# A change to a kernel

A Trainium2 kernel in raw Bass. Each change is traced through the code before it is run; then its result is given, and at the end why.

## The inputs

From the reference program:

~~~python
D_MODEL = 1024
BATCH = 1
SEQ = 256
DEPTH = 2
DEC_BATCH = 8
DEC_SEQ = 4
PAST_LEN = 1024
PAGE_SIZE = 128
N_HEADS = 16
N_KV_HEADS = 4
HEAD_DIM = D_MODEL // N_HEADS
Q_PER_KV = N_HEADS // N_KV_HEADS
IDX_HEADS = 16
IDX_DIM = 64
TOPK_MAX = 256
Q_BLOCK = 128
ATTN_SCALE = HEAD_DIM ** -0.5
INDEX_SCALE = (IDX_HEADS ** -0.5) * (IDX_DIM ** -0.5)
Q_COLS = N_HEADS * HEAD_DIM
KV_COLS = N_KV_HEADS * HEAD_DIM
QI_COLS = IDX_HEADS * IDX_DIM
IN_SPLITS = (Q_COLS, KV_COLS, KV_COLS, QI_COLS, IDX_DIM, IDX_HEADS)
IN_COLS = Q_COLS + 2 * KV_COLS + QI_COLS + IDX_DIM + IDX_HEADS
SSM_GROUP = 16
SSM_GROUPS = D_MODEL // SSM_GROUP
SSM_STATE = 64
DT_MIN = 0.001
DT_MAX = 0.1
D_FF = 2816
N_EXPERTS = 8
TOP_K_EXPERTS = 2
D_FF_EXPERT = 2816
N_ATTN_LAYERS = (DEPTH + 1) // 2
N_SSM_LAYERS = DEPTH // 2
RMS_EPS = 1e-6
kernel_name = "dsa_s5_hybrid_decode_step"
~~~

The reference program's inputs, by name, type and shape:

~~~text
x_prompt: float32 [1, 256, 1024]
x_sample: float32 [8, 4, 1024]
cache_k: float32 [1, 80, 128, 4, 64]
cache_v: float32 [1, 80, 128, 4, 64]
cache_kidx: float32 [1, 80, 128, 64]
state_s5_re: float32 [1, 8, 64, 64]
state_s5_im: float32 [1, 8, 64, 64]
page_table: int32 [8, 8]
attn_norm_g: float32 [1, 1024]
attn_w_in: float32 [1, 1024, 2640]
attn_g_q: float32 [1, 64]
attn_g_k: float32 [1, 64]
attn_g_kidx: float32 [1, 64]
attn_w_o: float32 [1, 1024, 1024]
dense_norm_g: float32 [1, 1024]
dense_w_gate: float32 [1, 1024, 2816]
dense_w_up: float32 [1, 1024, 2816]
dense_w_down: float32 [1, 2816, 1024]
s5_norm_g: float32 [1, 1024]
s5_w_in: float32 [1, 1024, 1024]
s5_a_re: float32 [1, 64, 64]
s5_a_im: float32 [1, 64, 64]
s5_log_dt: float32 [1, 64]
s5_b_re: float32 [1, 64, 64, 16]
s5_b_im: float32 [1, 64, 64, 16]
s5_c_re: float32 [1, 64, 16, 64]
s5_c_im: float32 [1, 64, 16, 64]
s5_d: float32 [1, 1024]
s5_w_glu: float32 [1, 1024, 2048]
moe_norm_g: float32 [1, 1024]
moe_w_router: float32 [1, 1024, 8]
moe_b_router: float32 [1, 8]
moe_w_gate: float32 [1, 8, 1024, 2816]
moe_w_up: float32 [1, 8, 1024, 2816]
moe_w_down: float32 [1, 8, 2816, 1024]
~~~

## The kernel

This version passes the check below. Parts that the changes do not touch are left out, as marked.

~~~python
import math
import numpy as np
import concourse.bass as bass
from concourse import mybir
P = 128
F32, BF16, I32 = mybir.dt.float32, mybir.dt.bfloat16, mybir.dt.int32
ALU, ACT, AX = mybir.AluOpType, mybir.ActivationFunctionType, mybir.AxisListType
D, KD = 1024, 8
TP, NB, TS = 256, 8, 4
NS = NB * TS
T = TP + NS
BLK = [(0, 128), (128, 128), (256, NS)]
NPG, PG = 8, 128
PAST = NPG * PG
NKEY = PAST + NS
POOL = 80
H, G, HD = 16, 4, 64
TOPK_P, TOPK_S = 64, 256
IDX_SCALE = (16 ** -0.5) * (64 ** -0.5)
ATT_SCALE = HD ** -0.5
FF, NF = 2816, 22
NE = 8
SJ = 32
L = 128
EPS = 1e-6
NEG, GONE = -1.0e30, -3.0e38
CAP = 128
ROUNDS = 3
CH, UNIT, RING = 1024, 3072, 6
U_IN, U_WO, U_GU, U_DN, U_S5 = 0, 7, 10, 25, 33
U_PRE = 41
MSLOTS = 11
KV_SLOTS = {1: (4, 5, 0), 2: (1, 2, 3)}
CQI, CKI, CQ, CK, CV = 0, 8, 9, 17, 19
ACT_STORES = 12
SCATTER_BANKS = (2, 3, 4, 7)
Y_BANKS = (0, 1, 2, 3, 4, 7)
def layout(parts):
    at, n = {}, 0
    for name, size in parts:
        at[name] = (n, size)
        n += size
    return at, n
CONST, NCONST = layout([("ident", 128), ("ones", 128), ("pair", 128), ("iota", 128), ("before", 128),
                        ("nc01", 512), ("wsel", 128), ("nmask", 32)])
CONSTB, NCONSTB = layout([("negid", 128), ("rows", 512)])
PARAM, NPARAM = layout([("g0", 8), ("g1", 8), ("g2", 8), ("g3", 8), ("gq", 1), ("dskip", 8), ("gk", 64),
                        ("gki", 64), ("br", 8), ("are", 32), ("aim", 32), ("ldt", 32), ("wr", 64)])
S5P, NS5P = layout([("bre", 512), ("bim", 512), ("s0", 512)])
A_CONST = 0
A_CONSTB = A_CONST + NCONST
A_PARAM = A_CONSTB + NCONSTB // 2
A_X = A_PARAM + NPARAM
A_XN = A_X + KD * T
A_RS = A_XN + KD * T
A_SP = A_RS + T
N_SP = 40 * SJ
A_PH = A_SP + N_SP
B_QI = A_PH
B_QIB = B_QI + KD * TP
B_KI = B_QIB + NB * 64
B_Q = B_KI + T
B_QB = B_Q + KD * T
B_KT = B_QB + NB * 64
B_KN = B_KT + 2 * T
B_VN = B_KN + 768
B_KIN = B_VN + 768
B_ST = B_KIN + 432
B_KV = B_ST + 128
B_PB = B_KV + 8192
N_PB = 4448
B_SC = B_PB + N_PB
B_SEL = B_SC + NKEY
B_SCP = B_SEL + NKEY // 2
B_SELP = B_SCP + 512
B_END = B_SELP + 256
D_H = A_PH
D_SG = D_H + NF * T
D_CS = D_SG + 2 * T
D_TMP = D_CS + 2 * SJ * L
D_END = D_TMP + SJ * L
S_CT = D_CS + 2 * SJ * L
S_BT = S_CT + 3 * SJ * 32
S_XS = S_BT + 2 * KD * 128
S_S5P = S_XS + 2 * SJ * 32
S_END = S_S5P + NS5P
S_U = A_PH
S_AB = S_U + KD * T
S_G = S_AB + 1024
S_GS = S_G + 512
S_PO = S_GS + 512
S_Z = S_PO + 1024
S_NB = S_Z + 256
assert S_NB + 1024 <= D_CS
M_XN = A_PH
M_RT = M_XN + 3 * D
N_RT = 640
M_S = M_RT + N_RT
M_SG = M_S + 3 * CAP
M_ST = M_SG + 3 * CAP
M_XG = M_ST + T
M_SI = M_XG + KD * CAP
M_HE = M_SI + 2 * CAP
M_YN = M_HE + 2 * CAP
M_RING = M_YN + D
M_END = M_RING + (MSLOTS - RING) * UNIT
A_END = max(B_END, D_END, S_END, M_END)
def build(nc, dr):
    arena = nc.alloc_sbuf_tensor("arena", [P, A_END], F32)
    ring = nc.alloc_sbuf_tensor("ring", [P, RING, UNIT], F32)
    pages = nc.alloc_sbuf_tensor("pages", [1, NB * NPG], I32)
    counts = nc.alloc_sbuf_tensor("counts", [1, 1], I32)
    ps = nc.alloc_psum_tensor("ps", [P, 8, 512], F32)
    def v(off, *dims):
        n = math.prod(dims)
        a = arena[:, off:off + n]
        if len(dims) == 1:
            return a
        names = "abcdef"[:len(dims)]
        return a.rearrange(f"p ({' '.join(names)}) -> p {' '.join(names)}", **dict(zip(names, dims)))
    def vb(off, *dims):
        n = math.prod(dims)
        a = arena[:, off:off + n // 2].bitcast(BF16)
        if len(dims) == 1:
            return a
        names = "abcdef"[:len(dims)]
        return a.rearrange(f"p ({' '.join(names)}) -> p {' '.join(names)}", **dict(zip(names, dims)))
    def const(name):
        o, n = CONST[name]
        return arena[:, A_CONST + o:A_CONST + o + n]
    def param(name):
        o, n = PARAM[name]
        return arena[:, A_PARAM + o:A_PARAM + o + n]
    def constb(name):
        o, n = CONSTB[name]
        return vb(A_CONSTB, NCONSTB)[:, o:o + n]
    ident, ones, pairsum, iota, before = (const(x) for x in ("ident", "ones", "pair", "iota", "before"))
# ... lines 138 to 143 left out
    x, xn, rstd = v(A_X, KD, T), v(A_XN, KD, T), v(A_RS, T)
    qi, qib = v(B_QI, KD, TP), v(B_QIB, NB, 2, 8, TS)
    kit, q, qb = v(B_KI, T), v(B_Q, KD, T), v(B_QB, NB, 2, 2, G, TS)
    kt = v(B_KT, 2, T)
# ... lines 148 to 156 left out
    sel = vb(B_SEL, NKEY)
    scp = v(B_SCP, 2, TP)
    selp = vb(B_SELP, 2, TP)
    hT, sg = v(D_H, NF, T), v(D_SG, 2, T)
    cs = v(D_CS, 2, SJ, L)
    ct = v(S_CT, 3, SJ, 32)
    bt = v(S_BT, 2, KD, 128)
    xs = v(S_XS, 2, SJ, NS)
    u = v(S_U, KD, T)
    nbre = v(S_S5P + S5P["bre"][0], SJ, 16)
# ... lines 167 to 174 left out
    def po_v(i, which):
        return v(S_PO + (i % 2) * 512 + which * 256, 2, L)
    def sp_(i, n=1):
        return v(A_SP + SJ * i, n * SJ)
    (DT, LR, LI, MAG, KK, RED, SINT, COST, ABR, ABI, DEN, FR, FI, T1, T2, T3, T4, T5) = range(18)
    PWR, CARRY, LASTG, FIN, EPSC = 18, 20, 22, 24, 26
    def ringc(n, part):
        return ring[:, n % RING, part * CH:(part + 1) * CH].rearrange("p (k m) -> p k m", k=KD)
    def past_keys(b):
        if b // 2 in (0, 3):
            return v(B_KV + (b % 2) * 4096, 2, PAST)
        return ring[:, KV_SLOTS[b // 2][2 * (b % 2)], 0:2 * PAST].rearrange("p (a k) -> p a k", a=2)
    def past_values(b, j):
        if b // 2 in (0, 3):
            return v(B_KV + (b % 2) * 4096 + 2048 + j * 256, 256)
        slots = KV_SLOTS[b // 2]
        if b % 2 == 0:
            return ring[:, slots[1], j * 256:(j + 1) * 256]
        return ring[:, slots[j // 4], 2048 + (j % 4) * 256:2304 + (j % 4) * 256]
    names = """const xin pages ld0 ld1 ld2 ld3 ld4 ld5 moe_in0 moe_in1 moe_in2 moe_in3 moe_in4 moe_in5 moe_in6 moe_in7
        moe_in8 moe_in9 moe_in10 unit sq ss rt xn bias qi_mm qi_ev z_bd ki_mm ki_ev ki_rt kin ki_tr ki_tc
        kidx idx relu wrep wr_mm wsel sc_mm sc sel q_mm q_ev q_sq q_ss q_rt q_st q_n qb kv_mm kv_ev kv_rt
        kv_v kn kt_mm kt pi_mm pi_relu pi_acc selp pl_mm pl_mx pl_e pl_n pt_mm pt_c po_mm po k_in0 k_in1
        k_in2 k_in3 v_in0 v_in1 v_in2 v_in3 sl_mm sl_mx sl_e sl_n st_mm st_c so_mm so wo_mm wo gu_mm gsil h
        dn_mm dn s5p s5c s5a s5b tab u_mm u bd bt_mm bt ctn bu_mm pin gin gs po_out y_mm zin z last carry xs hs
        ys_mm zs_in zs gl_mm gsg glu xt_mm xnat rl_mm route pos_mm rexp cnt mS mSt mStc mg_mm mxg mgu msil
        mh my msc_mm macc moe_end fin_mm fin_c out dve act""".split()
    S = {n: nc.alloc_semaphore(n) for n in names}
    def moe_slot(s):
        return ring[:, s, :] if s < RING else v(M_RING + (s - RING) * UNIT, UNIT)
    block = nc.Block()
    block.__enter__()
    def page(eng, b, j):
        i = b * NPG + j
        return eng.value_load(pages[0:1, i:i + 1], min_val=0, max_val=POOL - 1)
    def kv_place_free(eng, bp):
        if bp == 0:
            eng.wait_ge(S["idx"], 4)
        elif bp == 1:
            eng.wait_ge(S["unit"], 7)
        elif bp == 3:
            eng.wait_ge(S["so_mm"], 1)
    def expert_loads(eng, odd):
        def load(s, m):
            eng.dma_start(moe_slot(s), dr["wmoe"][bass.ds(m, 1)].rearrange("a p c -> p (a c)")
                          ).then_inc(S[f"moe_in{s}"], 16)
# ... lines 221 to 247 left out
        def load_unit(n):
            if n >= RING:
                sp.wait_ge(S["unit"], n - RING + 1)
            sp.dma_start(ring[:, n % RING, :], dr["wpre"][n]).then_inc(S[f"ld{n % RING}"], 16)
# ... lines 252 to 272 left out
        for i, (t0, nt) in enumerate(BLK):
# ... lines 274 to 278 left out
    def _(pe):
        mm = nc.tensor.matmul
        def unit_in(n):
            pe.wait_ge(S[f"ld{n % RING}"], 16 * (n // RING + 1))
        def norm_sums(i):
            pe.wait_ge(S["sq"], i + 1)
            for k in range(KD):
                m = mm(ps[:, 7, 0:T], ones, xn[:, k, :], start=(k == 0), stop=(k == KD - 1))
            m.then_inc(S["ss"], 1)
        def project(out, chunk, i=None):
            for k in range(KD):
                if i is not None:
                    pe.wait_ge(S["xn"], KD * i + k + 1)
                m = mm(out, chunk[:, k, :], xn[:, k, :], start=(k == 0), stop=(k == KD - 1))
            return m
# ... lines 294 to 305 left out
        for i, (t0, nt) in enumerate(BLK):
# ... lines 307 to 312 left out
        def q_chunk(c):
            n, part = U_IN + (CQ + c) // 3, (CQ + c) % 3
            unit_in(n)
            if c < 4:
                pe.wait_ge(S["qi_ev"], 4 + c + 1)
            else:
                pe.wait_ge(S["q_ev"], c - 3)
            project(ps[:, c % 4, 0:T], ringc(n, part)).then_inc(S["q_mm"], 1)
            if part == 2:
                pe.wait_ge(S["q_mm"], c + 1)
                pe.sem_inc(S["unit"], 1)
        for c in range(3):
            q_chunk(c)
        for i, (t0, nt) in enumerate(BLK):
            pe.wait_ge(S["kin"], 2 * i + 2)
            nc.tensor.transpose(ps[:, 4, t0:t0 + nt], kin[0:nt, i, 0:128], ident[0:nt, 0:nt]).then_inc(S["ki_tr"], 1)
        pe.wait_ge(S["wrep"], 1)
        mm(ps[:, 5, 0:NS], st[0:NS, :], ident[0:NS, 0:NS], start=True, stop=True).then_inc(S["wr_mm"], 1)
        pe.wait_ge(S["kidx"], 16 * NB * NPG)
        pe.wait_ge(S["ki_tc"], 1)
        for bp in range(4):
# ... lines 334 to 340 left out
            for b2 in range(2):
                b = 2 * bp + b2
                w = qib[:, b].rearrange("p r c t -> p (r c t)")
                o = slice(64 * b2, 64 * b2 + 64)
                mm(ps[o, base, :], w, kidx[:, b, 0:512], start=True, stop=True)
                mm(ps[o, base + 1, :], w, kidx[:, b, 512:1024], start=True, stop=True)
                m = mm(ps[o, base + 2, 0:NS], w, kit[:, TP:T], start=True, stop=True)
            m.then_inc(S["idx"], 1)
        pe.wait_ge(S["relu"], 4)
        for part, (c0, nn) in enumerate(((0, 512), (512, 512), (1024, NS))):
# ... lines 351 to 356 left out
        for i, (t0, nt) in enumerate(BLK):
# ... lines 358 to 369 left out
        for hf in range(2):
# ... lines 371 to 374 left out
            for c in range(4):
                m = mm(ps[:, 3 + c, 0:T], pairsum, sqq[:, (4 * hf + c) * T:(4 * hf + c + 1) * T], start=True, stop=True)
            m.then_inc(S["q_ss"], 1)
        pe.wait_ge(S["kn"], 1)
# ... lines 379 to 386 left out
        for qk in range(2):
            nk = 128 * (qk + 1)
            for c in range(8):
                if it >= 3:
                    pe.wait_ge(S["pi_relu"], it - 2)
                for r in range(2):
                    m = mm(ps[:, 2 + 2 * (it % 3) + r, 0:nk], qi[64 * r:64 * r + 64, c, qk * 128:(qk + 1) * 128],
                           kit[64 * r:64 * r + 64, 0:nk], start=True, stop=True)
                m.then_inc(S["pi_mm"], 1)
                it += 1
        groups = [(n, qk) for n in range(4) for qk in range(2)]
        def p_logits(i):
# ... lines 399 to 407 left out
            for g in range(G):
                o = ps[:, 2 * (i % 2) + g // 2, (g % 2) * 256:(g % 2) * 256 + nk]
                mm(o, negid, selp[:, qk, 0:nk], start=True, stop=False)
                m = mm(o, q[64 * r:64 * r + 64, 4 * p + g, qk * 128:(qk + 1) * 128], kt[64 * r:64 * r + 64, p, 0:nk],
                       start=False, stop=True)
            m.then_inc(S["pl_mm"], 1)
        def p_values(i):
# ... lines 415 to 436 left out
        def s_logits(bp):
# ... lines 438 to 448 left out
            for i, (c0, nn) in enumerate(parts):
                mm(ps[:, base + i, 0:nn], rows[0:NS, bp, :], sel[0:NS, c0:c0 + nn], start=True, stop=True)
            for b2 in range(2):
                b = 2 * bp + b2
                for p in range(2):
                    o = slice(64 * b2 + 32 * p, 64 * b2 + 32 * p + 32)
                    w = qb[:, b, p].rearrange("q r g t -> q (r g t)")
                    keys = past_keys(b)
                    for i, (c0, nn) in enumerate(parts):
                        rhs = keys[:, p, c0:c0 + nn] if i < 2 else kt[:, p, TP:T]
                        m = mm(ps[o, base + i, 0:nn], w, rhs, start=False, stop=True, skip_group_check=True)
            m.then_inc(S["sl_mm"], 1)
        def s_values(bp):
# ... lines 462 to 477 left out
            for b2 in range(2):
                for p in range(2):
                    col = 64 * b2 + 32 * p
                    o = ps[:, 3 * (bp % 2) + 2, 128 + col:128 + col + 32]
                    for j in range(9):
                        nk = 128 if j < 8 else NS
                        w = past_values(2 * bp + b2, j)[:, p * 128:(p + 1) * 128] if j < 8 else vn[0:NS, 2, p * 128:(p + 1) * 128]
                        m = mm(o, w, pt[0:nk, j, col:col + 32], start=(j == 0), stop=(j == 8))
            m.then_inc(S["so_mm"], 1)
        for bp in (0, 2):
# ... lines 488 to 492 left out
        pe.wait_ge(S["po"], 8)
        for mch in range(8):
            n, part = U_WO + mch // 3, mch % 3
            unit_in(n)
            if mch >= 4:
                pe.wait_ge(S["wo"], mch - 3)
            project(ps[:, mch % 4, 0:T], ringc(n, part)).then_inc(S["wo_mm"], 1)
            if part == 2 or mch == 7:
                pe.wait_ge(S["wo_mm"], mch + 1)
                pe.sem_inc(S["unit"], 1)
        norm_sums(1)
        for f in range(NF):
            for w in range(2):
                c = 2 * f + w
                n, part = U_GU + c // 3, c % 3
                unit_in(n)
                if f >= 3:
                    pe.wait_ge(S["h"], f - 2)
                m = project(ps[:, 3 * w + f % 3, 0:T], ringc(n, part), 1 if c == 0 else None)
                m.then_inc(S["gu_mm"], 1)
                if part == 2 or c == 2 * NF - 1:
                    pe.wait_ge(S["gu_mm"], c + 1)
                    pe.sem_inc(S["unit"], 1)
        for mch in range(8):
            n = U_DN + mch
            unit_in(n)
            if mch >= 2:
                pe.wait_ge(S["dn"], mch - 1)
            w = ring[:, n % RING, 0:NF * 128].rearrange("p (k m) -> p k m", k=NF)
            for f in range(NF):
                if mch == 0:
                    pe.wait_ge(S["h"], f + 1)
                m = mm(ps[:, 6 + mch % 2, 0:T], w[:, f, :], hT[:, f, :], start=(f == 0), stop=(f == NF - 1))
            m.then_inc(S["dn_mm"], 1)
            pe.wait_ge(S["dn_mm"], mch + 1)
            pe.sem_inc(S["unit"], 1)
        norm_sums(2)
        for mch in range(8):
            n, part = U_S5 + mch // 3, mch % 3
            unit_in(n)
            if mch >= 2:
                pe.wait_ge(S["u"], mch - 1)
            m = project(ps[:, 4 + mch % 2, 0:T], ringc(n, part), 2 if mch == 0 else None)
            m.then_inc(S["u_mm"], 1)
            if part == 2:
                pe.wait_ge(S["u_mm"], mch + 1)
                pe.sem_inc(S["unit"], 1)
        pe.wait_ge(S["bd"], 1)
        for part in range(2):
            if part:
                pe.wait_ge(S["bd"], 2)
            for mch in range(8):
                m = nc.tensor.transpose(ps[:, 2 * part + mch // 4, (mch % 4) * 128:(mch % 4) * 128 + 128],
                                        nbd[:, 4 * mch:4 * mch + 4].rearrange("p a b c -> p (a b c)"), ident)
            m.then_inc(S["bt_mm"], 1)
        pe.wait_ge(S["u"], 8)
        pe.wait_ge(S["bt"], 2)
        pe.wait_ge(S["ctn"], 1)
        def s_in(i):
            bk, j = i // SJ, i % SJ
            mch, qd = j // 4, j % 4
            if i >= 4:
                pe.wait_ge(S["pin"], i - 3)
            if bk == 0 and j % 8 == 0 and j >= 16:
                pe.wait_ge(S["xs"], j // 8 - 1)
            rws = slice(32 * qd, 32 * qd + 32)
            for part in range(2):
                if bk == 0:
                    sq, sm = j // 8, j % 8
                    col = sm * 2 * NS + part * NS
                    mm(ps[:, 6 + sq % 2, col:col + NS], bt[32 * sq:32 * sq + 32, part, sm, :],
                       u[32 * sq:32 * sq + 32, sm, TP:T], start=True, stop=True)
                m = mm(ps[:, i % 4, part * 128:part * 128 + 128], bt[rws, part, mch, :],
                       u[rws, mch, bk * L:(bk + 1) * L], start=True, stop=True)
            m.then_inc(S["bu_mm"], 1)
        def s_out(i):
            j = i % SJ
            mch, qd = i // 4, j % 4
            pe.wait_ge(S["po_out"], i + 1)
            if qd == 0 and mch >= 2:
                pe.wait_ge(S["zin"], mch - 1)
            pa, pb = po_v(i, 0), po_v(i, 1)
            o = ps[32 * qd:32 * qd + 32, 4 + mch % 2, 0:L]
            mm(o, ct[:, 0, j, :], pa[:, 0, :], start=True, stop=False)
            mm(o, ct[:, 2, j, :], pb[:, 1, :], start=False, stop=False)
            mm(o, ct[:, 1, j, :], pa[:, 1, :], start=False, stop=False)
            mm(o, ct[:, 1, j, :], pb[:, 0, :], start=False, stop=True).then_inc(S["y_mm"], 1)
        for i in range(2 * SJ + 5):
            if i < 2 * SJ:
                s_in(i)
            if i >= 5:
                s_out(i - 5)
        pe.wait_ge(S["hs"], 1)
        for mch in range(8):
            for qd in range(4):
                j = 4 * mch + qd
                o = ps[32 * qd:32 * qd + 32, 6, mch * NS:(mch + 1) * NS]
                mm(o, ct[:, 0, j, :], xs[:, 0, j, :], start=True, stop=False)
                m = mm(o, ct[:, 1, j, :], xs[:, 1, j, :], start=False, stop=True)
        m.then_inc(S["ys_mm"], 1)
        pe.wait_ge(S["z"], 16)
        pe.wait_ge(S["zs"], 1)
        for mch in range(8):
            if mch >= 2:
                pe.wait_ge(S["glu"], mch - 1)
            for w in range(2):
                c = 8 + 2 * mch + w
                n, part = U_S5 + c // 3, c % 3
                unit_in(n)
                project(ps[:, 2 * w + mch % 2, 0:T], ringc(n, part)).then_inc(S["gl_mm"], 1)
                if part == 2:
                    pe.wait_ge(S["gl_mm"], 2 * mch + w + 1)
                    pe.sem_inc(S["unit"], 1)
        norm_sums(3)
        pe.wait_ge(S["xn"], 32)
        for i, (t0, nt) in enumerate(BLK):
            for k in range(KD):
                m = mm(ps[0:nt, 6, i * 8:i * 8 + 8], xn[:, k, t0:t0 + nt], wr[:, k, :], start=(k == 0), stop=(k == KD - 1))
        m.then_inc(S["rl_mm"], 1)
        for i, (t0, nt) in enumerate(BLK):
            for hf in range(2):
                b = 2 * i + hf
                if b == 0:
                    pe.wait_ge(S["glu"], 8)
                for k in range(4):
                    m = nc.tensor.transpose(ps[0:nt, b, k * 128:(k + 1) * 128], xn[:, 4 * hf + k, t0:t0 + nt], ident)
                m.then_inc(S["xt_mm"], 1)
        pe.wait_ge(S["route"], 1)
        selm = v(M_RT + 24, 3, 8)
        for i, (t0, nt) in enumerate(BLK):
            for i2 in range(i):
                mm(ps[0:nt, 7, i * 8:i * 8 + 8], ones[:, 0:nt], selm[:, i2, :], start=(i2 == 0), stop=False)
            mm(ps[0:nt, 7, i * 8:i * 8 + 8], before[0:nt, 0:nt], selm[0:nt, i, :], start=(i == 0), stop=True)
        for i, (t0, nt) in enumerate(BLK):
            m = mm(ps[:, 7, 32:40], ones[0:nt, :], selm[0:nt, i, :], start=(i == 0), stop=(i == 2))
        m.then_inc(S["pos_mm"], 1)
        def gather(n):
            pe.wait_ge(S["mS"], n + 1)
            for k in range(KD):
                for i, (t0, nt) in enumerate(BLK):
                    m = mm(ps[:, 5 + k // 4, (k % 4) * 128:(k % 4) * 128 + CAP], xnat[0:nt, i, k * 128:(k + 1) * 128],
                           onehot[0:nt, i, :], start=(i == 0), stop=(i == 2))
                if k % 4 == 3:
                    m.then_inc(S["mg_mm"], 1)
        def expert(n):
            pe.wait_ge(S["mxg"], n * 2 + 2)
            def down(j):
                w = moe_slot(j % MSLOTS)[:, 2 * CH:3 * CH]
                pe.wait_ge(S["mh"], n * NF + (j + 1))
                if j == 0:
                    pe.wait_ge(S["macc"], n * 8 + 7)
                for hf in range(2):
                    m = mm(ps[:, 3 + hf, :], he[:, j % 2, :], w[:, hf * 512:(hf + 1) * 512],
                           start=(j == 0), stop=(j == NF - 1))
                m.then_inc(S["unit"], 1)
# ... lines 648 to 671 left out
            for k in range(KD):
                if k >= 4:
                    pe.wait_ge(S["macc"], n * 8 + (k + 5))
                mm(ps[:, SCATTER_BANKS[k % 4], 0:T], yn[:, k * 128:(k + 1) * 128], gatedT,
                   start=True, stop=True).then_inc(S["msc_mm"], 1)
        gather(0)
        with pe.Fori(0, NE) as n:
# ... lines 679 to 685 left out
        for i, (t0, nt) in enumerate(BLK):
# ... lines 687 to 692 left out
    def _(act):
        a = nc.scalar.activation
        cp = nc.scalar.copy
        eps = sp_(EPSC)[:, 0:1]
        def norm(i):
            a(xn.rearrange("p a b -> p (a b)"), x.rearrange("p a b -> p (a b)"), ACT.Square).then_inc(S["sq"], 1)
            act.wait_ge(S["ss"], i + 1)
            if i:
                act.wait_ge(S["xn"], KD * i)
            a(rstd, ps[:, 7, 0:T], ACT.Sqrt, bias=eps, scale=1.0 / D).then_inc(S["rt"], 1)
# ... lines 703 to 713 left out
        for c in range(8):
            act.wait_ge(S["qi_mm"], c + 1)
            b = ps[:, c % 4, :]
            cp(qi[:, c, :], b[:, 0:TP])
            for r in range(2):
                o = slice(64 * r, 64 * r + 64)
                m = cp(qib[o, :, r, c, :], b[o, TP:T].rearrange("p (b t) -> p b t", b=NB))
            m.then_inc(S["qi_ev"], 1)
        for i, (t0, nt) in enumerate(BLK):
            act.wait_ge(S["ki_mm"], i + 1)
            if i:
                act.wait_ge(S["ki_ev"], i)
            cp(kin[0:nt, i, 0:64], ps[0:nt, 4 + i, 0:64])
            a(kin[0:nt, i, 128:144], ps[0:nt, 4 + i, 64:80], ACT.Copy, scale=IDX_SCALE)
            a(st[0:nt, 16:80], ps[0:nt, 4 + i, 0:64], ACT.Square, accum_out=st[0:nt, i:i + 1]).then_inc(S["ki_ev"], 1)
        act.wait_ge(S["ki_ev"], 3)
        a(st[:, 4:7], st[:, 0:3], ACT.Sqrt, bias=eps, scale=1.0 / HD).then_inc(S["ki_rt"], 1)
        for c in range(3):
            act.wait_ge(S["q_mm"], c + 1)
            cp(q[:, c, :], ps[:, c % 4, 0:T]).then_inc(S["q_ev"], 1)
        act.wait_ge(S["ki_tr"], 3)
        cp(kit, ps[:, 4, 0:T]).then_inc(S["ki_tc"], 1)
        for bp in range(4):
            act.wait_ge(S["idx"], bp + 1)
# ... lines 738 to 740 left out
        for c in range(3, 8):
            act.wait_ge(S["q_mm"], c + 1)
            cp(q[:, c, :], ps[:, c % 4, 0:T]).then_inc(S["q_ev"], 1)
        for i, (t0, nt) in enumerate(BLK):
            act.wait_ge(S["kv_mm"], i + 1)
            cp(kn[0:nt, i, :], ps[0:nt, 4 + i, 0:256])
            cp(vn[0:nt, i, :], ps[0:nt, 4 + i, 256:512]).then_inc(S["kv_ev"], 1)
            act.wait_ge(S["kv_ev"], i + 1)
        act.wait_ge(S["sc_mm"], 1)
# ... lines 750 to 759 left out
        act.wait_ge(S["kt_mm"], 1)
        cp(kt, ps[:, 0:2, 0:T]).then_inc(S["kt"], 1)
        act.wait_ge(S["kn"], 1)
        act.wait_ge(S["kin"], 6)
        for i, (t0, nt) in enumerate(BLK):
# ... lines 765 to 789 left out
            for g in range(G):
                m = a(v(B_PB + (i % 2) * 1024, G, 256)[:, g, 0:nk],
                      ps[:, 2 * (i % 2) + g // 2, (g % 2) * 256:(g % 2) * 256 + nk], ACT.Exp,
                      bias=stt[:, 4 + g:5 + g], scale=ATT_SCALE, accum_out=stt[:, 8 + g:9 + g])
            m.then_inc(S["pl_e"], 1)
        def p_turn(i):
            n, qk = groups[i]
            act.wait_ge(S["pt_mm"], i + 1)
            if i >= 2:
                act.wait_ge(S["po_mm"], i - 1)
            cp(v(B_PB + 2048 + (i % 2) * 1024, 2, 512)[:, 0:qk + 1, :], ps[:, 4:5 + qk, :]).then_inc(S["pt_c"], 1)
        for i in range(9):
            if i < 8:
                p_exp(i)
            if i:
                p_turn(i - 1)
        def s_exp(bp):
            act.wait_ge(S["sl_mx"], bp + 1)
            if bp == 0:
                act.wait_ge(S["po_mm"], 8)
            if bp >= 2:
                act.wait_ge(S["st_mm"], 3 * (bp - 1))
            b = ps[:, 3 * (bp % 2):3 * (bp % 2) + 3, :].rearrange("p a b -> p (a b)")
            stt = st[:, 64 + 16 * (bp % 2):80 + 16 * (bp % 2)]
            a(prob[bp % 2], b[:, 0:NKEY], ACT.Exp, bias=stt[:, 1:2], scale=ATT_SCALE, accum_out=stt[:, 2:3]
              ).then_inc(S["sl_e"], 1)
        def s_turn(bp):
            for gi in range(3):
                k = 3 * bp + gi
                act.wait_ge(S["st_mm"], k + 1)
                if gi == 0 and bp >= 2:
                    act.wait_ge(S["so_mm"], bp - 1)
                pt = probt[bp % 2].rearrange("p a b -> p (a b)")
                if gi < 2:
                    cp(pt[:, gi * 512:gi * 512 + 512], ps[:, 6 + k % 2, :]).then_inc(S["st_c"], 1)
                else:
                    cp(pt[0:NS, 1024:1152], ps[0:NS, 6 + k % 2, 0:128]).then_inc(S["st_c"], 1)
        for bp in (0, 2):
            s_exp(bp)
            s_exp(bp + 1)
            s_turn(bp)
            s_turn(bp + 1)
        act.wait_ge(S["wo"], 8)
        act.wait_ge(S["act"], 16 * 9)
        norm(1)
        for f in range(NF):
            act.wait_ge(S["gu_mm"], 2 * f + 1)
            if f >= 2:
                act.wait_ge(S["h"], f - 1)
            a(sg[:, f % 2, :], ps[:, f % 3, 0:T], ACT.Silu).then_inc(S["gsil"], 1)
        act.wait_ge(S["dn"], 8)
        norm(2)
        for mch in range(8):
            act.wait_ge(S["u_mm"], mch + 1)
            cp(u[:, mch, :], ps[:, 4 + mch % 2, 0:T]).then_inc(S["u"], 1)
        for part in range(2):
            act.wait_ge(S["bt_mm"], part + 1)
            cp(bt[:, part].rearrange("p a b -> p (a b)"),
               ps[:, 2 * part:2 * part + 2, :].rearrange("p a b -> p (a b)")).then_inc(S["bt"], 1)
        for i in range(2 * SJ + 8):
            if i < SJ and i % 8 == 7:
                act.wait_ge(S["bu_mm"], i + 1)
                cp(xs[:, :, i // 8:SJ:4, :].rearrange("p a j t -> p j a t"),
                   ps[:, 6 + (i // 8) % 2, :].rearrange("p (j a t) -> p j a t", j=8, a=2)).then_inc(S["xs"], 1)
            k = i - 2
            if 0 <= k < 2 * SJ:
                act.wait_ge(S["gs"], k + 1)
                if k == SJ:
                    act.wait_ge(S["carry"], 1)
                gv = v(S_GS + (k % 2) * 256, 2, L)
                cp(v(A_SP + SJ * LASTG, 2, SJ)[:, :, k % SJ], gv[:, :, L - 1]).then_inc(S["last"], 1)
            zi = i // 4 - 2
            if i % 4 == 3 and 0 <= zi < 16:
                act.wait_ge(S["zin"], zi + 1)
                bk, mch = zi // 8, zi % 8
                a(xn[:, mch, bk * L:(bk + 1) * L], v(S_Z, 2, L)[:, zi % 2, :], ACT.Gelu_apprx_tanh).then_inc(S["z"], 1)
        act.wait_ge(S["zs_in"], 1)
        a(xn[:, :, TP:T], v(S_Z, KD, NS), ACT.Gelu_apprx_tanh).then_inc(S["zs"], 1)
        for mch in range(8):
            act.wait_ge(S["gl_mm"], 2 * mch + 2)
            if mch >= 2:
                act.wait_ge(S["glu"], mch - 1)
            a(v(S_G, 2, T)[:, mch % 2, :], ps[:, 2 + mch % 2, 0:T], ACT.Sigmoid).then_inc(S["gsg"], 1)
        act.dma_start(dr["s5p_out"], v(A_SP + SJ * FIN, 2 * SJ)).then_inc(S["act"], 16)
        for part in range(2):
            act.dma_start(dr["s5s_out"][part], v(S_PO, 2, SJ, NB)[:, part]).then_inc(S["act"], 16)
        act.wait_ge(S["glu"], 8)
        norm(3)
        for b in range(6):
            i, hf = b // 2, b % 2
            nt = BLK[i][1]
            act.wait_ge(S["xt_mm"], b + 1)
            m = cp(xnat[0:nt, i, hf * 512:(hf + 1) * 512], ps[0:nt, b, :])
        m.then_inc(S["xnat"], 1)
        act.wait_ge(S["rexp"], 1)
        lg = v(M_RT, 3, 8)
        for i in range(3):
            m = a(v(M_RT + 48, 3, 8)[:, i, :], lg[:, i, :], ACT.Exp, bias=v(M_RT + 72, 3, 8)[:, i, 0:1])
        m.then_inc(S["rexp"], 1)
        def gathered(n):
            for hf in range(2):
                act.wait_ge(S["mg_mm"], n * 2 + (hf + 1))
                cp(xg[:, 4 * hf:4 * hf + 4, :].rearrange("p a b -> p (a b)"), ps[:, 5 + hf, :]).then_inc(S["mxg"], 1)
        def expert(n):
            for j in range(NF):
                act.wait_ge(S["mgu"], n * NF + (j + 1))
                if j > 1:
                    act.wait_ge(S["mh"], n * NF + (j - 1))
                a(sil[:, j % 2, :], ps[:, j % 3, 0:CAP], ACT.Silu).then_inc(S["msil"], 1)
                if j == 4:
                    act.wait_ge(S["mSt"], n + 1)
                    cp(gatedT, ps[:, 7, 0:T]).then_inc(S["mStc"], 1)
            gathered(n + 1)
        gathered(0)
        with act.Fori(0, NE) as n:
            expert(n)
        act.wait_ge(S["cnt"], 1)
        more = act.value_load(counts[0:1, 0:1], min_val=0, max_val=T)
        with act.If(more > CAP):
            with act.Fori(NE, ROUNDS * NE) as n:
                expert(n)
        for b in range(6):
            i, hf = b // 2, b % 2
            nt = BLK[i][1]
            act.wait_ge(S["fin_mm"], b + 1)
            cp(xnat[0:nt, i, hf * 512:(hf + 1) * 512], ps[0:nt, Y_BANKS[b], :]).then_inc(S["fin_c"], 1)
    @block.vector
    def _(dve):
        V = nc.vector
        chained = [0]
        def link(ins):
            chained[0] += 1
            ins.then_inc(S["dve"], 1)
            dve.wait_ge(S["dve"], chained[0])
        V.memset(sp_(EPSC)[:, 0:1], EPS).then_inc(S["bias"], 1)
        link(V.memset(v(B_KN, B_KV - B_KN), 0.0))
        def norm(i):
            dve.wait_ge(S["rt"], i + 1)
            link(V.reciprocal(rstd, rstd))
            for k in range(KD):
                V.scalar_tensor_tensor(out=xn[:, k, :], in0=x[:, k, :], scalar=gains[i][:, k:k + 1], in1=rstd,
                                       op0=ALU.mult, op1=ALU.mult).then_inc(S["xn"], 1)
        dve.wait_ge(S["const"], 48)
        norm(0)
        def tt(o, a_, b_, op):
            link(V.tensor_tensor(sp_(o), sp_(a_), sp_(b_), op))
        def ts(o, a_, s1, op0, s2=None, op1=None):
            if op1 is None:
                link(V.tensor_scalar(sp_(o), sp_(a_), s1, None, op0))
            else:
                link(V.tensor_scalar(sp_(o), sp_(a_), s1, s2, op0, op1))
        def reduce_angle(o, src):
            big = 1.5 * 2.0 ** 23
            ts(T2, src, 1.0 / (2 * math.pi), ALU.mult, big, ALU.add)
            ts(T2, T2, big, ALU.subtract)
            c1 = 6.28125
            c2 = float((np.float32(2 * math.pi - c1).view(np.uint32) & np.uint32(0xFFFFF000)).view(np.float32))
            c3 = 2 * math.pi - c1 - c2
            link(V.scalar_tensor_tensor(out=sp_(o), in0=sp_(T2), scalar=-c1, in1=sp_(src), op0=ALU.mult, op1=ALU.add))
            link(V.scalar_tensor_tensor(out=sp_(o), in0=sp_(T2), scalar=-c2, in1=sp_(o), op0=ALU.mult, op1=ALU.add))
            link(V.scalar_tensor_tensor(out=sp_(o), in0=sp_(T2), scalar=-c3, in1=sp_(o), op0=ALU.mult, op1=ALU.add))
            ts(o, o, 3.1415925, ALU.min, -3.1415925, ALU.max)
# ... lines 952 to 978 left out
        for i, (t0, nt) in enumerate(BLK):
# ... lines 980 to 998 left out
        def topk(work, mx, rounds, parts=P):
            for _ in range(rounds):
                link(V.max(mx, work))
                link(V.match_replace(work, mx, work, GONE))
# ... lines 1003 to 1023 left out
        for r in range(2):
            o = slice(64 * r, 64 * r + 64)
            for p in range(2):
                src = q[o, 4 * p:4 * p + 4, TP:T].rearrange("p g (b t) -> p b g t", b=NB)
                m = V.tensor_copy(qb[o, :, p, r], src)
        m.then_inc(S["qb"], 1)
        it = 0
        for qk in range(2):
            nk = 128 * (qk + 1)
            acc = scp[:, qk, 0:nk]
            for c in range(8):
                dve.wait_ge(S["pi_relu"], it + 1)
                for r in range(2):
                    w = kin[:, qk, 128 + 2 * c + r:129 + 2 * c + r]
                    src = relu_p[:, it % 4, r * nk:(r + 1) * nk]
                    if c == 0 and r == 0:
                        m = V.tensor_scalar(acc, src, w, None, ALU.mult)
                    else:
# ... lines 1042 to 1052 left out
        def p_max(i):
            nk = 128 * (groups[i][1] + 1)
            stt = st[:, 16 * (i % 2):16 * (i % 2) + 16]
            dve.wait_ge(S["pl_mm"], i + 1)
            src = ps[:, 2 * (i % 2):2 * (i % 2) + 2, :].rearrange("p a (b c) -> p (a b) c", c=256)[:, :, 0:nk]
            link(V.tensor_reduce(stt[:, 0:4], src, AX.X, ALU.max, negate=True))
            V.tensor_scalar(stt[:, 4:8], stt[:, 0:4], ATT_SCALE, None, ALU.mult).then_inc(S["pl_mx"], 1)
        def p_norm(i):
            nk = 128 * (groups[i][1] + 1)
            stt = st[:, 16 * (i % 2):16 * (i % 2) + 16]
            dve.wait_ge(S["pl_e"], i + 1)
            link(V.reciprocal(stt[:, 12:16], stt[:, 8:12]))
            pr = v(B_PB + (i % 2) * 1024, G, 256)[:, :, 0:nk]
            V.tensor_tensor(pr, pr, stt[:, 12:16].unsqueeze(2).broadcast_to([P, G, nk]), ALU.mult
                            ).then_inc(S["pl_n"], 1)
        def p_out(i):
            n, qk = groups[i]
            p, r = n // 2, n % 2
            o = slice(64 * r, 64 * r + 64)
            dve.wait_ge(S["po_mm"], i + 1)
            V.tensor_copy(xn[o, 4 * p:4 * p + 4, qk * 128:(qk + 1) * 128],
                          ps[o, 6 + i % 2, :].rearrange("p (g t) -> p g t", g=G)).then_inc(S["po"], 1)
# ... lines 1075 to 1082 left out
        def s_max(bp):
            stt = st[:, 64 + 16 * (bp % 2):80 + 16 * (bp % 2)]
            b = ps[:, 3 * (bp % 2):3 * (bp % 2) + 3, :].rearrange("p a b -> p (a b)")
            dve.wait_ge(S["sl_mm"], bp + 1)
            link(V.tensor_reduce(stt[:, 0:1], b[:, 0:NKEY], AX.X, ALU.max, negate=True))
            V.tensor_scalar(stt[:, 1:2], stt[:, 0:1], ATT_SCALE, None, ALU.mult).then_inc(S["sl_mx"], 1)
            dve.wait_ge(S["sl_e"], bp + 1)
            link(V.reciprocal(stt[:, 3:4], stt[:, 2:3]))
            V.tensor_scalar(prob[bp % 2], prob[bp % 2], stt[:, 3:4], None, ALU.mult).then_inc(S["sl_n"], 1)
        def s_done(bp):
            dve.wait_ge(S["so_mm"], bp + 1)
            for r in range(2):
                o = slice(64 * r, 64 * r + 64)
                for b2 in range(2):
                    t0 = TP + (2 * bp + b2) * TS
                    src = ps[o, 3 * (bp % 2) + 2, 128 + 64 * b2:192 + 64 * b2].rearrange(
                        "q (p r g t) -> q p r g t", p=2, r=2, g=G)[:, :, r]
                    dst = xn[o, :, t0:t0 + TS].rearrange("q (p g) t -> q p g t", p=2)
                    m = V.tensor_copy(dst, src)
            m.then_inc(S["so"], 1)
# ... lines 1103 to 1107 left out
        for mch in range(8):
            dve.wait_ge(S["wo_mm"], mch + 1)
            V.tensor_tensor(x[:, mch, :], x[:, mch, :], ps[:, mch % 4, 0:T], ALU.add).then_inc(S["wo"], 1)
        dve.wait_ge(S["act"], 16 * 9)
        norm(1)
        def h_chunk(f):
            dve.wait_ge(S["gsil"], f + 1)
            dve.wait_ge(S["gu_mm"], 2 * f + 2)
            V.tensor_tensor(hT[:, f, :], sg[:, f % 2, :], ps[:, 3 + f % 3, 0:T], ALU.mult).then_inc(S["h"], 1)
        def rotations(w, part):
            c0, s0_ = cs[:, 0], cs[:, 1]
            if w == 0:
                link(V.tensor_copy(cs[:, part, :, 0], sp_(SINT if part else COST)))
                return
            t1, t2 = (v(D_TMP + i * SJ * L // 2, SJ * w).rearrange("p (a b) -> p a b", a=SJ) for i in range(2))
            cw = c0[:, :, w - 1:w].broadcast_to([P, SJ, w])
            sw = s0_[:, :, w - 1:w].broadcast_to([P, SJ, w])
            V.tensor_tensor(t1, s0_[:, :, 0:w] if part else c0[:, :, 0:w], cw, ALU.mult)
            link(V.tensor_tensor(t2, c0[:, :, 0:w] if part else s0_[:, :, 0:w], sw, ALU.mult))
            link(V.tensor_tensor(cs[:, part, :, w:2 * w], t1, t2, ALU.add if part else ALU.subtract))
        for f in range(NF):
            h_chunk(f)
            if 2 <= f < 18:
                rotations((1 << ((f - 2) // 2)) // 2, f % 2)
        dve.sem_inc(S["tab"], 1)
        for mch in range(8):
            dve.wait_ge(S["dn_mm"], mch + 1)
            V.tensor_tensor(x[:, mch, :], x[:, mch, :], ps[:, 6 + mch % 2, 0:T], ALU.add).then_inc(S["dn"], 1)
        norm(2)
        dve.wait_ge(S["s5p"], 16)
        link(V.memset(v(S_NB, 1024), 0.0))
        t1, t2 = v(S_AB, SJ, 16), v(S_G, SJ, 16)
        frb = sp_(FR).unsqueeze(2).broadcast_to([P, SJ, 16])
        fib = sp_(FI).unsqueeze(2).broadcast_to([P, SJ, 16])
        for part in range(2):
            V.tensor_tensor(t1, nbim if part else nbre, frb, ALU.mult)
            link(V.tensor_tensor(t2, nbre if part else nbim, fib, ALU.mult))
            if part:
                dve.wait_ge(S["bt_mm"], 1)
            for g2 in range(2):
                o = slice(64 * g2, 64 * g2 + 64)
                link(V.tensor_tensor(nbd[o, :, g2, :], t1[o], t2[o], ALU.add if part else ALU.subtract))
            dve.sem_inc(S["bd"], 1)
        dve.wait_ge(S["s5c"], 16)
        link(V.tensor_scalar(ct[:, 2], ct[:, 0], -1.0, None, ALU.mult))
        V.tensor_scalar(ct[:, 1], ct[:, 1], -1.0, None, ALU.mult).then_inc(S["ctn"], 1)
        link(V.memset(v(A_SP + SJ * CARRY, 2 * SJ), 0.0))
        carry = v(A_SP + SJ * CARRY, 2, SJ)
        lastg = v(A_SP + SJ * LASTG, 2, SJ)
        fin = v(A_SP + SJ * FIN, 2, SJ)
        def unrotate(dst):
            cl, sl = cs[:, 0, :, L - 1], cs[:, 1, :, L - 1]
            V.tensor_tensor(sp_(T1), lastg[:, 0], cl, ALU.mult)
            link(V.tensor_tensor(sp_(T2), lastg[:, 1], sl, ALU.mult))
            V.tensor_tensor(sp_(T3), lastg[:, 1], cl, ALU.mult)
            link(V.tensor_tensor(sp_(T4), lastg[:, 0], sl, ALU.mult))
            V.tensor_tensor(dst[:, 0], sp_(T1), sp_(T2), ALU.subtract)
            return V.tensor_tensor(dst[:, 1], sp_(T3), sp_(T4), ALU.add)
        def rotate_in(i):
            dve.wait_ge(S["bu_mm"], i + 1)
            if i >= 2:
                dve.wait_ge(S["gin"], i - 1)
            bu = ps[:, i % 4, 0:2 * L].rearrange("p (a b) -> p a b", a=2)
            V.tensor_tensor(v(S_AB + (i % 2) * 512, 2, 2, L), bu.unsqueeze(1).broadcast_to([P, 2, 2, L]),
                            cs[:, :, i % SJ].unsqueeze(2).broadcast_to([P, 2, 2, L]), ALU.mult).then_inc(S["pin"], 1)
        def sum_in(i):
            ab, gin = v(S_AB + (i % 2) * 512, 2, 2, L), v(S_G + (i % 2) * 256, 2, L)
            dve.wait_ge(S["pin"], i + 1)
            if i >= 2:
                dve.wait_ge(S["gs"], i - 1)
            V.tensor_tensor(gin[:, 0], ab[:, 0, 0], ab[:, 1, 1], ALU.add)
            V.tensor_tensor(gin[:, 1], ab[:, 0, 1], ab[:, 1, 0], ALU.subtract).then_inc(S["gin"], 1)
        def scan(i):
            j = i % SJ
            gin, gs = v(S_G + (i % 2) * 256, 2, L), v(S_GS + (i % 2) * 256, 2, L)
            dve.wait_ge(S["gin"], i + 1)
            if i >= 2:
                dve.wait_ge(S["po_out"], i - 1)
                dve.wait_ge(S["last"], i - 1)
            mg = sp_(MAG)[:, j:j + 1].broadcast_to([P, L])
            V.tensor_tensor_scan(gs[:, 0], mg, gin[:, 0], carry[:, 0, j:j + 1], ALU.mult, ALU.add)
            V.tensor_tensor_scan(gs[:, 1], mg, gin[:, 1], carry[:, 1, j:j + 1], ALU.mult, ALU.add).then_inc(S["gs"], 1)
        def z_in(zi):
            bk, mch = zi // 8, zi % 8
            dve.wait_ge(S["y_mm"], 4 * (zi + 1))
            if zi >= 2:
                dve.wait_ge(S["z"], zi - 1)
            V.scalar_tensor_tensor(out=v(S_Z, 2, L)[:, zi % 2, :], in0=u[:, mch, bk * L:(bk + 1) * L],
                                   scalar=param("dskip")[:, mch:mch + 1], in1=ps[:, 4 + zi % 2, 0:L],
                                   op0=ALU.mult, op1=ALU.add).then_inc(S["zin"], 1)
        for i in range(2 * SJ + 2):
            if i < 2 * SJ:
                rotate_in(i)
            if 1 <= i <= 2 * SJ:
                sum_in(i - 1)
            if i - 2 == SJ:
                dve.wait_ge(S["last"], SJ)
                unrotate(carry).then_inc(S["carry"], 1)
                dve.wait_ge(S["carry"], 1)
            if i >= 2:
                scan(i - 2)
            if i % 4 == 1 and 9 <= i < 2 * SJ:
                z_in((i - 9) // 4)
        dve.wait_ge(S["xs"], SJ // 8)
        dve.wait_ge(S["last"], 2 * SJ)
        link(unrotate(fin))
        xv = xs.rearrange("p a j (b t) -> p a j b t", b=NB)
        abr = sp_(ABR).unsqueeze(2).broadcast_to([P, SJ, NB])
        abi = sp_(ABI).unsqueeze(2).broadcast_to([P, SJ, NB])
        ta, tb = v(S_AB, SJ, NB), v(S_G, SJ, NB)
        dve.wait_ge(S["gs"], 2 * SJ)
        for t in range(TS):
            hr, hi = (s0[:, 0], s0[:, 1]) if t == 0 else (xv[:, 0, :, :, t - 1], xv[:, 1, :, :, t - 1])
            for part in range(2):
                V.tensor_tensor(ta, hi if part else hr, abr, ALU.mult)
                link(V.tensor_tensor(tb, hr if part else hi, abi, ALU.mult))
                link(V.tensor_tensor(ta, ta, tb, ALU.add if part else ALU.subtract))
                link(V.tensor_tensor(xv[:, part, :, :, t], xv[:, part, :, :, t], ta, ALU.add))
        dve.sem_inc(S["hs"], 1)
        for zi in range(14, 16):
            z_in(zi)
        dve.wait_ge(S["y_mm"], 64)
        dve.wait_ge(S["po_out"], 64)
        link(V.tensor_copy(v(S_PO, 2, SJ, NB), xv[:, :, :, :, TS - 1]))
        dve.wait_ge(S["ys_mm"], 1)
        dve.wait_ge(S["z"], 16)
        zs = v(S_Z, KD, NS)
        link(V.tensor_tensor(zs, u[:, :, TP:T], param("dskip").unsqueeze(2).broadcast_to([P, KD, NS]), ALU.mult))
        V.tensor_tensor(zs, zs, ps[:, 6, 0:KD * NS].rearrange("p (a b) -> p a b", a=KD), ALU.add).then_inc(S["zs_in"], 1)
        for mch in range(8):
            sgm = v(S_G, 2, T)[:, mch % 2, :]
            dve.wait_ge(S["gsg"], mch + 1)
            link(V.tensor_tensor(sgm, sgm, ps[:, mch % 2, 0:T], ALU.mult))
            V.tensor_tensor(x[:, mch, :], x[:, mch, :], sgm, ALU.add).then_inc(S["glu"], 1)
        norm(3)
        R = lambda k: v(M_RT + 24 * k, 3, 8)
        lg, selm, ex, mx, gt, eq, comb, pos = (R(k) for k in range(8))
        link(V.memset(v(M_RT, N_RT), 0.0))
        dve.wait_ge(S["rl_mm"], 1)
        for i, (t0, nt) in enumerate(BLK):
            link(V.tensor_tensor(lg[0:nt, i, :], ps[0:nt, 6, i * 8:i * 8 + 8], param("br")[0:nt, :], ALU.add))
        for i in range(3):
            link(V.max(mx[:, i, :], lg[:, i, :]))
        second = mx[:, :, 1:2].broadcast_to([P, 3, 8])
        link(V.tensor_tensor(gt, lg, second, ALU.is_gt))
        link(V.tensor_tensor(eq, lg, second, ALU.is_equal))
        link(V.tensor_reduce(v(M_RT + 200, 3), gt, AX.X, ALU.add))
        for i in range(3):
            link(V.tensor_tensor_scan(pos[:, i, :], ones[:, 0:8], eq[:, i, :], v(M_RT + 200, 3)[:, i:i + 1],
                                      ALU.mult, ALU.add))
        link(V.tensor_scalar(pos, pos, 2.0, None, ALU.is_le))
        link(V.tensor_tensor(eq, eq, pos, ALU.mult))
        V.tensor_tensor(selm, gt, eq, ALU.add).then_inc(S["route"], 1)
        dve.wait_ge(S["route"], 1)
        link(V.tensor_scalar(mx, mx, -1.0, None, ALU.mult))
        dve.sem_inc(S["rexp"], 1)
        dve.wait_ge(S["rexp"], 2)
        link(V.tensor_tensor(comb, ex, selm, ALU.mult))
        link(V.tensor_reduce(v(M_RT + 200, 3), comb, AX.X, ALU.add))
        link(V.reciprocal(v(M_RT + 208, 3), v(M_RT + 200, 3)))
        link(V.tensor_tensor(comb, comb, v(M_RT + 208, 3).unsqueeze(2).broadcast_to([P, 3, 8]), ALU.mult))
        dve.wait_ge(S["pos_mm"], 1)
        posr, selr, comr = v(M_RT + 240, 3, 24), v(M_RT + 320, 3, 24), v(M_RT + 400, 3, 24)
        for rd in range(ROUNDS):
# ... lines 1272 to 1282 left out
        def select(n):
            for i, (t0, nt) in enumerate(BLK):
                c = n + 24 * i
                V.tensor_scalar(onehot[0:nt, i, :], iota[0:nt, :], posr[0:nt, bass.ds(c, 1)],
                                selr[0:nt, bass.ds(c, 1)], ALU.is_equal, ALU.mult)
                m = V.tensor_scalar(gated[0:nt, i, :], iota[0:nt, :], posr[0:nt, bass.ds(c, 1)],
                                    comr[0:nt, bass.ds(c, 1)], ALU.is_equal, ALU.mult)
            m.then_inc(S["mS"], 1)
# ... lines 1291 to 1346 left out
def shape_constants():
    c = np.zeros((P, NCONST), np.float32)
    p = np.arange(P)
    def put(name, a):
        o, n = CONST[name]
        c[:a.shape[0], o:o + n] = a.reshape(a.shape[0], n)
# ... lines 1353 to 1356 left out
    put("before", p[:, None] < p[None, :])
    key = np.arange(TP)
    put("nc01", np.stack([key[None, :] > (p + 128 * b)[:, None] for b in range(2)], 1))
    b2, t = p // 64, p % TS
# ... lines 1361 to 1370 left out
def lay_out(i):
    f = {k: np.asarray(a) for k, a in i.items()}
    c, cb = shape_constants()
    xall = np.concatenate([f["x_prompt"].reshape(TP, D), f["x_sample"].reshape(NS, D)])
    out = {"consts": c, "constsb": cb,
           "xt": xall.reshape(T, KD, P).transpose(2, 1, 0).reshape(P, KD * T),
           "page_table": f["page_table"].reshape(1, NB * NPG).astype(np.int32)}
    def chunk(w, cols):
        return w[:, cols].reshape(KD, P, -1).transpose(1, 0, 2).reshape(P, CH)
    w = f["attn_w_in"][0]
    heads = lambda hs: np.concatenate([np.arange(h * HD, (h + 1) * HD) for h in hs])
    chunks = [chunk(w, slice(1536 + 128 * k, 1664 + 128 * k)) for k in range(8)]
    kiw = np.zeros((D, 128), np.float32)
    kiw[:, 0:80] = w[:, 2560:2640]
    chunks.append(chunk(kiw, slice(0, 128)))
    order = [heads((8 * p + g, 8 * p + 4 + g)) for p in range(2) for g in range(G)]
    chunks += [chunk(w, o) for o in order]
    chunks += [chunk(w, slice(1024 + 128 * k, 1152 + 128 * k)) for k in range(4)]
    wo = f["attn_w_o"][0][np.concatenate(order)]
    chunks += [chunk(wo, slice(128 * k, 128 * k + 128)) for k in range(8)] + [np.zeros((P, CH), np.float32)]
    wg, wu, wd = f["dense_w_gate"][0], f["dense_w_up"][0], f["dense_w_down"][0]
    for k in range(NF):
        s = slice(128 * k, 128 * k + 128)
        chunks += [chunk(wg, s), chunk(wu, s)]
    chunks.append(np.zeros((P, CH), np.float32))
    units = [np.concatenate(chunks[k:k + 3], 1) for k in range(0, len(chunks), 3)]
    for k in range(8):
        dn = wd[:, 128 * k:128 * k + 128].reshape(NF, P, 128).transpose(1, 0, 2).reshape(P, NF * 128)
        units.append(np.concatenate([dn, np.zeros((P, UNIT - NF * 128), np.float32)], 1))
    chunks = [chunk(f["s5_w_in"][0], slice(128 * k, 128 * k + 128)) for k in range(8)]
    for k in range(8):
        chunks += [chunk(f["s5_w_glu"][0], slice(o + 128 * k, o + 128 * k + 128)) for o in (0, D)]
    units += [np.concatenate(chunks[k:k + 3], 1) for k in range(0, len(chunks), 3)]
    out["wpre"] = np.stack(units)
# ... lines 1405 to 1407 left out
    for src, part in ((mg, 0), (mu, 1)):
# ... lines 1409 to 1417 left out
    def put(name, a):
        o, n = PARAM[name]
        pr[:, o:o + n] = a
# ... lines 1421 to 1444 left out
OUTS = {"y": (T, D), "kout": (T, 256), "vout": (T, 256), "kiout": (T, 64), "s5p_out": (P, 2 * SJ),
        "s5s_out": (2, P, SJ, NB)}
def kernel(**inputs):
# ... lines 1448 to 1451 left out
    dr = {k: nc.dram_tensor(k, a.shape, mybir.dt.from_np(a.dtype), kind="ExternalInput").ap() for k, a in arrays.items()}
    for k, shape in OUTS.items():
        dr[k] = nc.dram_tensor(k, shape, F32, kind="ExternalOutput").ap()
    build(nc, dr)
    r = run_bass_kernel_spmd(nc, [arrays], core_ids=[0]).results[0]
    y, k, v, ki = (r[n] for n in ("y", "kout", "vout", "kiout"))
    prompt = lambda a, *s: a[0:TP].reshape(s)
    sample = lambda a, *s: a[TP:T].reshape(s)
    sp = r["s5p_out"].reshape(2, 64, 2, SJ).transpose(2, 3, 0, 1).reshape(2, 1, 1, 64, 64)
    ss = r["s5s_out"].reshape(2, 2, 64, SJ, NB).transpose(0, 4, 3, 1, 2).reshape(2, 1, NB, 64, 64)
    return (prompt(y, 1, TP, D), sample(y, NB, TS, D),
            prompt(k, 1, 1, TP, 4, HD), prompt(v, 1, 1, TP, 4, HD), prompt(ki, 1, 1, TP, 64),
            sp[0], sp[1],
            sample(k, 1, NB, TS, 4, HD), sample(v, 1, NB, TS, 4, HD), sample(ki, 1, NB, TS, 64),
            ss[0], ss[1])
~~~

## The check

Each version is built for the chip and then run in the instruction-level simulator with its race detector on. The run must end, and the outputs must be finite and agree with the reference within bounds. A version can fail by a data race, a semaphore race, a deadlock, NaN or inf, wrong values, a read of memory that it has not written, or a refusal by the build. The simulator fills memory that was never written with NaN and refuses most reads of bytes that still belong to an earlier tile.

## Change 1, to the kernel above

~~~diff
--- before.py
+++ after.py
@@ -550,20 +550,15 @@
         pe.wait_ge(S["ctn"], 1)
         def s_in(i):
             bk, j = i // SJ, i % SJ
-            mch, qd = j // 4, j % 4
+            mch, rws = j // 4, slice(32 * (j % 4), 32 * (j % 4) + 32)
+            nt = L + bk * NS
             if i >= 4:
                 pe.wait_ge(S["pin"], i - 3)
-            if bk == 0 and j % 8 == 0 and j >= 16:
-                pe.wait_ge(S["xs"], j // 8 - 1)
-            rws = slice(32 * qd, 32 * qd + 32)
+            if i >= SJ + 4:
+                pe.wait_ge(S["xs"], i - SJ - 3)
             for part in range(2):
-                if bk == 0:
-                    sq, sm = j // 8, j % 8
-                    col = sm * 2 * NS + part * NS
-                    mm(ps[:, 6 + sq % 2, col:col + NS], bt[32 * sq:32 * sq + 32, part, sm, :],
-                       u[32 * sq:32 * sq + 32, sm, TP:T], start=True, stop=True)
-                m = mm(ps[:, i % 4, part * 128:part * 128 + 128], bt[rws, part, mch, :],
-                       u[rws, mch, bk * L:(bk + 1) * L], start=True, stop=True)
+                m = mm(ps[:, i % 4, part * nt:part * nt + nt], bt[rws, part, mch, :], u[rws, mch, bk * L:bk * L + nt],
+                       start=True, stop=True)
             m.then_inc(S["bu_mm"], 1)
         def s_out(i):
             j = i % SJ
@@ -847,10 +842,10 @@
             cp(bt[:, part].rearrange("p a b -> p (a b)"),
                ps[:, 2 * part:2 * part + 2, :].rearrange("p a b -> p (a b)")).then_inc(S["bt"], 1)
         for i in range(2 * SJ + 8):
-            if i < SJ and i % 8 == 7:
+            if SJ <= i < 2 * SJ:
                 act.wait_ge(S["bu_mm"], i + 1)
-                cp(xs[:, :, i // 8:SJ:4, :].rearrange("p a j t -> p j a t"),
-                   ps[:, 6 + (i // 8) % 2, :].rearrange("p (j a t) -> p j a t", j=8, a=2)).then_inc(S["xs"], 1)
+                cp(xs[:, :, i - SJ, :], ps[:, i % 4, 0:2 * (L + NS)].rearrange("p (a t) -> p a t", a=2)[:, :, L:L + NS]
+                   ).then_inc(S["xs"], 1)
             k = i - 2
             if 0 <= k < 2 * SJ:
                 act.wait_ge(S["gs"], k + 1)
@@ -1167,7 +1162,8 @@
             dve.wait_ge(S["bu_mm"], i + 1)
             if i >= 2:
                 dve.wait_ge(S["gin"], i - 1)
-            bu = ps[:, i % 4, 0:2 * L].rearrange("p (a b) -> p a b", a=2)
+            nt = L + i // SJ * NS
+            bu = ps[:, i % 4, 0:2 * nt].rearrange("p (a b) -> p a b", a=2)[:, :, 0:L]
             V.tensor_tensor(v(S_AB + (i % 2) * 512, 2, 2, L), bu.unsqueeze(1).broadcast_to([P, 2, 2, L]),
                             cs[:, :, i % SJ].unsqueeze(2).broadcast_to([P, 2, 2, L]), ALU.mult).then_inc(S["pin"], 1)
         def sum_in(i):
@@ -1208,7 +1204,7 @@
                 scan(i - 2)
             if i % 4 == 1 and 9 <= i < 2 * SJ:
                 z_in((i - 9) // 4)
-        dve.wait_ge(S["xs"], SJ // 8)
+        dve.wait_ge(S["xs"], SJ)
         dve.wait_ge(S["last"], 2 * SJ)
         link(unrotate(fin))
         xv = xs.rearrange("p a j (b t) -> p a j b t", b=NB)
~~~

### Trace

1. The hunks, in order.
 - PE `s_in`: the separate 32-column sample matmuls into banks 6 and 7 go. Block 1 streams `nt = L + bk * NS` = 160 columns, with parts at columns 0 and `nt` of bank `i % 4`. The `xs` wait becomes `i - SJ - 3` for `i >= SJ + 4`.
 - ACT loop: four copies at `i % 8 == 7` in block 0 become 32 copies at `SJ <= i < 2 * SJ`. They read columns L..L+NS of each part of bank `i % 4` and write `xs[:, :, i - SJ, :]`.
 - DVE `rotate_in`: the PSUM view gets a part pitch of 128 or 160.
 - DVE, before the sample recurrence: `xs` is awaited at 32 instead of 4.

2. Shapes. At i=0, bk=0, nt=128, and the columns are 0:128 and 128:256 as before. At i=32, bk=1, nt=160: `u[rws, mch, 128:288]` ends at T=288, and the PSUM columns are 0:160 and 160:320, inside the 512 of one bank. At i=63, mch=7 and rws=96:128, with the same columns. Sample columns are 256:288 of `u`, so they sit at offset 128..159 of each part, which is what `[:, :, L:L + NS]` takes. Every byte read by either consumer was written by the same pair of matmuls.

3. Is the state index the same? The old code wrote `xs` at `i // 8:SJ:4`, that is 4·sm+sq, from `bt[32*sq.., part, sm]`. The new code takes j=i-32, mch=j//4 and row group j%4, so j=4·mch+qd. With sm=mch and sq=qd these agree. All 32 indices are covered by i=32..63.

4. PSUM bits. Each output is one matmul with `start=True`. Part 1's flag clears written bits over the bank, not part 0's data, and nothing accumulates there. Both parts use one row group, so no two row tiles meet in a bank inside one trip, and neighbouring trips use neighbouring banks. That closes the accumulation question.

5. Bank reuse by PE. At i=36, bank 0 was last used by i=32. `pin >= 33` means `rotate_in(32)` completed, and `xs >= 1` means ACT's copy of 32 completed. At i=63, `pin >= 60` and `xs >= 28` cover i=59. At i=32..35 the previous users were i=28..31, which have no ACT copy, so `pin` suffices. Overwriting before reading is excluded.

6. The removed wait `j >= 16` protected banks 6 and 7. `s_in` no longer writes them, so it leaves nothing open there. The later writer of bank 6, the `ys_mm` group, waits `hs`, which follows DVE's `xs >= 32`. The gate matmuls in banks 0..3 wait `z` and `zs`, later still.

7. Operands. The DVE view is now [2 step 0][2 step 160][128 step 1]. Three free dims already appear in the other input, `cs[:, :, i % SJ].unsqueeze(2)`, with non-collapsible steps. Only one tensor input is in PSUM. The ACT copy has two free dims and an SBUF output with a 2-part pitch. No operand rule is broken in the printed lines.

8. Can the new ACT wait close a cycle? At ACT trip i it waits `bu_mm >= i + 1`. PE reaches `s_in(i)` after `s_out(i - 6)`, which needs `po_out >= i - 5`, hence scan i-6, at DVE trip i-4. `scan(k)` needs `last >= k - 1`, which ACT gives by trip k. At i=34 DVE asks for `last >= 32`, given by ACT at trip 33 after `bu_mm >= 34`; PE supplies that without `carry`. ACT at trip 34 asks for `carry` only after its copy. At the end, ACT trip 63 gives `xs` = 32 and trip 65 gives `last` = 64, then DVE proceeds to `hs` and `z_in(14)`. The printed dependencies all point backward, so no deadlock is visible. The producer of `po_out` is not printed, but its increments are unchanged.

9. Semaphore counts. `xs` is incremented by ACT alone, in order, 32 times. Thresholds 1..28 on PE and 32 on DVE are each met by one definite increment. There is no semaphore race.

10. Do the two consumers of bank `i % 4` meet? For i=32, DVE does `dve.wait_ge(S["bu_mm"], i + 1)`, then the `tensor_tensor` reading bank 0. ACT does `act.wait_ge(S["bu_mm"], i + 1)`, then `cp(xs[:, :, i - SJ, :], ps[:, i % 4, ...` from bank 0. Both wait for `bu_mm >= 33`. Does another line order them? DVE's only further wait is `gin >= 31`; ACT's previous trip waits `gs >= 30`. Neither is `pin` or `xs` of trip 32. The same holds at i=48 (bank 0) and i=63 (bank 3).

11. Does it matter when both are reads? The columns are disjoint, and no bytes are changed by either, so a byte-level race does not arise. The Trainium skill's PSUM page, however, states that any two different engines touching one bank and the same 32-partition quadrant at once collide, ScalarE read against VectorE read included and at disjoint columns too, with wrong data for the readers. Both accesses span all 128 partitions. The DVE one covers 512 elements, so overlap over 32 trips is very likely.

12. The kernel before the change kept these apart: DVE read banks 0..3 while ACT read banks 6 and 7 for the samples. The change removes that separation and puts nothing in its place. Whether the detector counts two reads of a bank as a conflict is the open point; the Trainium skill does not say.

13. Weighing. Values, indices, thresholds and reuse all close. The one fault is the unordered pair of step 10, first met at i=32. A PSUM bank conflict between ACT and DVE is the forecast, with real doubt because both accesses are reads; if they are tolerated, the version would pass.

Verdict before the run: it fails with a data race (chance of passing: 45 in 100).

### Result

The version failed with a data race.

~~~text
PsumBankConflict: PSUM bank conflict (core 0): Activation READ(ps) and the earlier DVE READ(ps) both use PSUM bank 0, partitions 0-31, and nothing orders them: the earlier instruction is DVE instruction #553 and engine Activation is only synchronized with DVE instructions through #552.
Prior Instruction I-7229 : DVE TensorTensor wait:S[gin]>=31 out=[dt.float32@arena_set+10449:[[31953, 128], [1, 512]]] in=[dt.float32@ps_set:[[4096, 128], [0, 2], [160, 2], [1, 128]], dt.float32@arena_set+15057:[[31953, 128], [4096, 2], [0, 2], [1, 128]]] op=AluOpType.mult  update:S[pin]++1
Current Instruction I-5584 : ACT TensorCopy wait:S[bu_mm]>=33 out=[dt.float32@arena_set+28369:[[31953, 128], [1024, 2], [1, 32]]] in=[dt.float32@ps_set+128:[[4096, 128], [160, 2], [1, 32]]]  update:S[xs]++1
~~~

## Trying a fix

Step 10 found this pair: DVE #553, which updates `pin`, is `rotate_in(32)` reading bank 0, and the ACT instruction waiting `bu_mm` >= 33 is the sample copy. ACT knows DVE only through #552; it must wait for `pin` of its own trip.

~~~diff
--- before.py
+++ after.py
@@ -844,4 +844,5 @@
         for i in range(2 * SJ + 8):
             if SJ <= i < 2 * SJ:
+                act.wait_ge(S["pin"], i + 1)
                 act.wait_ge(S["bu_mm"], i + 1)
                 cp(xs[:, :, i - SJ, :], ps[:, i % 4, 0:2 * (L + NS)].rearrange("p (a t) -> p a t", a=2)[:, :, L:L + NS]
~~~

Each copy now follows `rotate_in(i)`, and the next reader of that bank, `rotate_in(i + 4)`, follows PE's `xs` wait for the copy. The new risk is a cycle: DVE trip 34 asks for `last` >= 32, given at ACT trip 33, which needs only `pin` >= 34 from DVE trip 33. `carry` is awaited after the copy. The `z_in` waits also point backward. A hidden fault in left-out lines is the remaining doubt. Chance of passing: 92 in 100.

The patched version passed the check.

The run confirms that `pin` >= i + 1 orders each pair of readers, and the check met no second fault; the patched version was not run on a chip. It cures the fault and keeps the whole change, giving up only the overlap of copy and product in one trip. The retained `bu_mm` wait is redundant. The forecast's "needs only `pin` >= 34" is false: `act.wait_ge(S["gs"], k + 1)` also asks for `gs` >= 32, likewise from DVE trip 33.

## Why change 1 failed

The deciding rule is on the Trainium skill's PSUM page: two engines in one bank and quadrant at once collide, whatever columns they touch. Before the change, separate banks kept these two readers apart. On a chip (not run), overlapping reads would raise `PSUM_COLLISION`, status 1004, and mostly return wrong data.

The trace in hindsight. Steps 10 and 11 decided it and hold. Step 10's list of ACT's earlier waits omits trip 31's `zin >= 6`, but `z_in(5)` runs in DVE trip 29, older than `scan(29)`, so the conclusion stands. The result settles the doubt of steps 12 and 13: the checker does count two reads of one bank. Step 11's "very likely" overlap is a guess about timing and was not run on a chip. Step 8 leans on the unprinted producer of `po_out`; the patched version, whose ACT wait is stricter, ends without deadlock.

To carry over. When a change lets a second engine read a PSUM bank in the same 32-partition quadrant, check that a semaphore orders the two readers with each other, not only each of them after the matmul; disjoint columns and read-only access do not excuse it.
